# A change to a kernel

A Trainium2 kernel in raw Bass. Each change is traced through the code before it is run; then its result is given, and at the end why.

## The inputs

From the reference program:

~~~python
D_MODEL = 1024
BATCH = 1
SEQ = 512
DEPTH = 2
DEC_BATCH = 8
DEC_SEQ = 8
PAST_LEN = 2048
PAGE_SIZE = 128
N_EVEN = (DEPTH + 1) // 2
N_ODD = DEPTH // 2
RMS_EPS = 1e-6
D_A = D_MODEL // 2
POOL_WINDOWS = (2, 4, 8, 16)
POOL_GROUP = D_A // len(POOL_WINDOWS)
POOL_HIST = max(POOL_WINDOWS) - 1
H_B = 4
HD_B = 64
D_B = H_B * 2 * HD_B
Q_BLOCK = 128
D_C = D_MODEL // 2
CONV_W = 3
D_WINDOWS = ((128, 1), (512, 4), (2048, 16))
H_DG = 8
HD_D = 64
D_DG = H_DG * HD_D
D_FF = 4 * D_MODEL
D_IN_AB = D_A + 3 * D_B
D_IN_CD = 3 * D_C + 3 * len(D_WINDOWS) * D_DG
D_MIX_AB = D_A + D_B
D_MIX_CD = D_C + D_DG
kernel_name = "hybrid_pool_diffattn_shortconv_dilated_step"
_drawn_inputs = setup_inputs
def setup_inputs(seed: int = 0) -> dict:
    key = jax.random.key(seed)
    ks = jax.random.split(key, 24)
    f32 = jnp.float32
    n_pages = PAST_LEN // PAGE_SIZE
    n_pool = (DEC_BATCH * n_pages * 5) // 4
    def nrm(k, shape, scale=1.0):
        return jax.random.normal(k, shape, f32) * scale
    page_table = jax.random.permutation(ks[0], n_pool)[:DEC_BATCH * n_pages].reshape(DEC_BATCH, n_pages).astype(jnp.int32)
    d_bufs = [nrm(ks[1 + g], (N_ODD, DEC_BATCH, min(w, PAST_LEN), 2, H_DG, HD_D)) for g, (w, _) in enumerate(D_WINDOWS)]
    return {
        'x_prompt': nrm(ks[4], (BATCH, SEQ, D_MODEL)),
        'x_sample': nrm(ks[5], (DEC_BATCH, DEC_SEQ, D_MODEL)),
        'state_a_pool': nrm(ks[6], (N_EVEN, DEC_BATCH, POOL_HIST, D_A)),
        'cache_b_kv': nrm(ks[7], (N_EVEN, n_pool, PAGE_SIZE, 2, H_B, 2 * HD_B)),
        'state_c_conv': nrm(ks[8], (N_ODD, DEC_BATCH, CONV_W - 1, D_C)),
        'cache_d0_kv': d_bufs[0],
        'cache_d1_kv': d_bufs[1],
        'cache_d2_kv': d_bufs[2],
        'page_table': page_table,
        'norm_mix_g': 1.0 + nrm(ks[9], (DEPTH, D_MODEL), 0.05),
        'norm_mlp_g': 1.0 + nrm(ks[10], (DEPTH, D_MODEL), 0.05),
        'norm_out_g': 1.0 + nrm(ks[11], (D_MODEL,), 0.05),
        'w_in_ab': nrm(ks[12], (N_EVEN, D_MODEL, D_IN_AB), D_MODEL ** -0.5),
        'w_out_ab': nrm(ks[13], (N_EVEN, D_MIX_AB, D_MODEL), D_MIX_AB ** -0.5),
        'a_mix': nrm(ks[14], (N_EVEN, len(POOL_WINDOWS), POOL_GROUP, POOL_GROUP), POOL_GROUP ** -0.5),
        'a_scale': 1.0 + nrm(ks[15], (N_EVEN, D_A), 0.1),
        'b_lam': nrm(ks[16], (N_EVEN, 4, HD_B), 0.1),
        'b_subln_g': 1.0 + nrm(ks[17], (N_EVEN, 2 * HD_B), 0.05),
        'w_in_cd': nrm(ks[18], (N_ODD, D_MODEL, D_IN_CD), D_MODEL ** -0.5),
        'w_out_cd': nrm(ks[19], (N_ODD, D_MIX_CD, D_MODEL), D_MIX_CD ** -0.5),
        'c_conv_w': nrm(ks[20], (N_ODD, CONV_W, D_C), CONV_W ** -0.5),
        'w_up': nrm(ks[21], (DEPTH, D_MODEL, D_FF), D_MODEL ** -0.5),
        'w_down': nrm(ks[22], (DEPTH, D_FF, D_MODEL), D_FF ** -0.5),
    }
def setup_inputs(seed=0):
    import zlib
    import numpy as np
    out = dict(_drawn_inputs(seed))
    spreads = {}
    factors = {}
    for name, (base, spread) in spreads.items():
        noise = np.random.default_rng([zlib.crc32(name.encode()), seed]).standard_normal(out[name].shape)
        drawn = base * np.exp(spread * noise) if base else spread * noise
        out[name] = __import__('jax').numpy.asarray(drawn.astype(out[name].dtype))
    for name, factor in factors.items():
        out[name] = (out[name] * factor).astype(out[name].dtype)
    return out
~~~

## The kernel

This version passes the check below. Parts that the changes do not touch are left out, as marked.

~~~python
from contextlib import ExitStack, contextmanager
import numpy as np
import concourse.bass as bass
from concourse import mybir
F32 = mybir.dt.float32
F32R = mybir.dt.float32r
I32 = mybir.dt.int32
ALU = mybir.AluOpType
ACT = mybir.ActivationFunctionType
AX = mybir.AxisListType
ds = bass.ds
P = 128
D = 1024
KT_N = D // P
SEQ, NB, TS = 512, 8, 8
NS = NB * TS
N = SEQ + NS
NH = N // 2
# ... lines 19 to 23 left out
WIN, DIL = (128, 512, 2048), (1, 4, 16)
FF = 4 * D
T_AB, T_OA, T_M0 = 0, 16, 24
ROUNDS, MLP_T = 14, 68
T_CD = T_M0 + MLP_T
# ... lines 29 to 111 left out
def build(nc, a):
    with ExitStack() as ctx:
        sem = lambda name: ctx.enter_context(nc.semaphore(name))
        pp = [ctx.enter_context(nc.psum_tensor(f"pp{i}", [P, 1024], F32)) for i in range(4)]
        bank = [pp[i // 2][:, 512 * (i % 2):512 * (i % 2) + 512] for i in range(8)]
        halves = [pp[i][:, :].rearrange("p (h c) -> p h c", h=2)[:, :, 0:NH] for i in range(4)]
        acc = pp[0:2]
        acc_h = halves[0:2]
# ... lines 120 to 123 left out
        def at(name, word, words, dt=F32):
            assert word + words <= total, (name, word + words, total)
            return nc.alloc_sbuf_tensor_at(name, [P, words], dt, offset=base + 4 * word)
        def tiles(t, n, first=0):
            return t[:, first * N:(first + n) * N].rearrange("p (k n) -> p k n", n=N)
        W_X, W_A, W_B = 0, KT_N * N, 3 * KT_N * N
        W_RAW = W_B + 2 * KT_N * N
        W_W = W_RAW + 4096
        W_PROJ = W_W + 4096
        W_TMP = W_PROJ + 16 * N
        W_CONST = W_TMP + 6 * N
        W_G = W_CONST + NC_
        W_S = W_G + 64
# ... lines 137 to 140 left out
        ahk, alk, bhk, blk = (tiles(t, 8) for t in (a_hi, a_lo, b_hi, b_lo))
# ... lines 142 to 145 left out
        whi_v = [t[:, :].rearrange("p (k n) -> p k n", k=KT_N) for t in whi]
        wlo_v = [t[:, :].rearrange("p (k n) -> p k n", k=KT_N) for t in wlo]
        proj = at("proj", W_PROJ, 16 * N)
        pk = tiles(proj, 16)
        rnorm = at("rnorm", W_TMP, N)
        r_h = rnorm[:, :].rearrange("p (h c) -> p h c", h=2)
# ... lines 152 to 159 left out
        ident, ones = cc("ident"), cc("ones")
        G_MIX, G_MLP, G_OUT, G_SCALE, G_CONV, G_SUBLN, G_HEAD = 0, 16, 32, 40, 44, 56, 57
        W_V, W_K, W_Q, W_E = W_S, W_S + 2048, W_S + 3072, W_S + 6144
        W_QST = W_S + 7168
        W_STAT = W_TMP + 3 * N
# ... lines 165 to 169 left out
        kv_v = [t[:, :].rearrange("p (g v f) -> p g v f", g=4, v=2) for t in kvring]
# ... lines 171 to 173 left out
        q_s = qkv_s[:, :, 0:256].rearrange("p g (i n) -> p g i n", i=4)
        k_s = qkv_s[:, :, 256:512].rearrange("p g (i n) -> p g i n", i=4)
        v_s = qkv_s[:, :, 512:1024]
        e2 = [at(f"e{i}", W_E + 512 * i, 512) for i in range(2)]
        q_st = at("q_st", W_QST, 384)[:, :].rearrange("p (g i c) -> p g i c", g=3, i=4)
        neglam = at("neglam", W_QST + 384, 2)
        pages = nc.alloc_sbuf_tensor_at("pages", [1, P], I32, offset=base + 4 * (W_Q + 2928))
        lam_in = at("lam_in", W_E, 256)
        lam_t = at("lam_t", W_E + 256, 132)
        pt_l0 = [at(f"pt_l0{i}", W_K + 512 * i, 512) for i in range(2)]
# ... lines 184 to 195 left out
        orun0 = at("orun0", W_TMP + N, 1024)
        pool_a = at("pool_a", W_Q + 1024, 2 * 528)[:, :].rearrange("p (i c) -> p i c", i=2)
        pool_s = at("pool_s", W_Q + 1024 + 1056, 2 * 184)[:, :].rearrange("p (i b c) -> p i b c", i=2, b=NB)
        hist_f = at("hist_f", W_Q + 1024 + 1056 + 368, 480)[:, :].rearrange("p (g b c) -> p g b c", g=4, b=NB)
# ... lines 200 to 205 stand in the diff
        kt1 = at("kt1", W_B + 6144, 2048)[:, :].rearrange("p (i g n) -> p i g n", i=4, g=4)
        prod2 = [at(f"prod2{u}", W_B + 6144 + 512 * u, 512) for u in range(2)]
        qtok2 = at("qtok2", W_B + 7168, 512, F32R)
        qdup2 = at("qdup2", W_B + 6144 + 512, 512)
        qhi2, both2 = at("qhi2", W_B + 6144, 512, F32R), at("both2", W_B + 7808, NS, F32R)
        st2 = at("st2", W_B + 7680, P)
# ... lines 212 to 254 left out
        S_NEG, S_TMP, S_ALPHA, S_SUM, S_RUN, S_REC, S_COMB = 0, 9, 10, 19, 28, 32, 40
        samp0 = at("samp0", W_STAT, 512)
# ... lines 257 to 265 left out
        whi_ready, wlo_ready = sem("whi_ready"), sem("wlo_ready")
        tile_done, acc_free = sem("tile_done"), sem("acc_free")
        ahi_ready, a_ready = sem("ahi_ready"), sem("a_ready")
# ... lines 269 to 275 left out
        dve_step, pool_step = sem("dve_step"), sem("pool_step")
# ... lines 277 to 282 left out
        gains_q, qs_saved = sem("gains_or_q_ready"), sem("qs_saved")
        hist_ps, hist_done, rows_ps, rows_done, rows_out = (sem(n) for n in
            ("hist_ps", "hist_done", "rows_ps", "rows_done", "rows_out"))
# ... lines 286 to 292 left out
        S0 = {n: sem(f"sa0_{n}") for n in
              ("kv00", "kv01", "kv10", "kv11", "kv20", "kv21", "kv30", "kv31", "q", "kt_ps", "kt_a", "kt_d", "s", "neg", "e",
               "pt_ps", "pt", "o_ps", "o", "fin", "fin_ps", "fin_d")}
# ... lines 296 to 316 left out
        GO = (2, 1, 0)
# ... lines 318 to 327 left out
        NP, NB0 = NB // 2, 9
# ... lines 329 to 345 left out
        def each_pair(engine, body):
            body(0)
# ... lines 348 to 361 stand in the diff
                engine.wait_ge(semaphore, value)
        def keys_beside(j, i, keys, pages):
            if i < NB0 - 2:
# ... lines 365 to 381 stand in the diff
            src = a[f"cache_d{g}_kv"][0][b].rearrange("(i s) v h e -> i s v (h e)", s=DIL[g])[:, s_, kv, :]
            if kv == 0:
                if NK <= j < NK + 64:
                    eng.wait_ge(s1_kt_d, 1 + j - NK + 1)
                elif j >= NK:
                    eng.wait_ge(s1_kt_ps, 1 + j - NK + 1)
# ... lines 388 to 415 left out
        def _(sp):
            def unit(w, col, n, slot, wait=True):
                if wait:
                    sp.wait_ge(wlo_ready, 2 * n - 2)
                sp.dma_start(raw_v[slot].rearrange("p k j n -> p k (j n)"),
                             w.rearrange("(k p) n -> p k n", p=P)[:, :, ds(col, 256)]).then_inc(raw_loaded[slot], 16)
            def matrix(w, t0, n_tiles, first=0):
                if n_tiles // 4 - first == 1:
                    for s in range(2):
                        unit(w, 512 * first + 256 * s, t0 // 2 + 2 * first + s, s)
                    return
                with sp.Fori(first, n_tiles // 4) as i:
                    for s in range(2):
                        unit(w, i * 512 + 256 * s, i * 2 + t0 // 2 + s, s)
            def mlp_weights(L, t0, before_last=None):
# ... lines 431 to 449 left out
                with sp.Fori(1, 7) as i:
# ... lines 451 to 454 left out
                if before_last:
# ... lines 456 to 465 stand in the diff
                    for c in range(5):
                        n = 5 * T + c
# ... lines 468 to 470 left out
                        if c < 4:
                            src = k_buf[c][:, :] if kv == 0 else v_all[:, c, :]
                            v = out_p[0, 0].rearrange("t v h e -> t v (h e)")[:, kv, :]
                            if T == 0:
                                dst = v[P * c:P * c + P, :]
                            elif g == 0:
                                dst = v
                            elif g == 1:
                                dst = v.rearrange("(l r) f -> r l f", r=4)[c]
                            else:
                                dst = v.rearrange("(l c r) f -> c r l f", c=4, r=4)[c]
# ... lines 482 to 485 left out
                        else:
                            src = k_buf[c][0:NS, :] if kv == 0 else v_s[0:NS, g, :]
                            v = out_s[0].rearrange("b t v h e -> b t v (h e)")
                            dst = v[:, v.shape[1] - TS:, kv, :]
                        sp.dma_start(dst, src).then_inc(k_out[c] if kv == 0 else vout, 16)
            w_ab, w_oa = a["w_in_ab"][0], a["w_out_ab"][0]
# ... lines 492 to 496 left out
                             ).then_inc(s_x2[h], 16)
# ... lines 498 to 507 stand in the diff
            sp.dma_start(a_mix[:, :].rearrange("p (g d) -> p g d", g=4),
# ... lines 509 to 522 stand in the diff
            sp.wait_ge(S0["s"], NB0 * NP - 1)
            unit(w_oa, 256, T_OA // 2 + 1, 1)
            unit(w_oa, 512, T_OA // 2 + 2, 0)
            unit(w_oa, 768, T_OA // 2 + 3, 1)
# ... lines 527 to 589 left out
        def _(pe):
# ... lines 591 to 677 left out
            def token_major(T, k_tiles, v_tiles, g):
                for c in range(5):
                    for kv, (ps, done) in enumerate(((tk_ps, tk_done), (tv_ps, tv_done))):
                        bk = bank[4 + c % 2 + 2 * kv]
                        if c >= 2:
                            pe.wait_ge(done, 5 * T + c - 1)
                        rows = P if c < 4 else NS
                        for i in range(4):
                            tile = (k_tiles, v_tiles)[kv][:, i, :]
# ... lines 687 to 702 stand in the diff
                        pe.wait_ge(S["q"], j * 4 + 4)
# ... lines 704 to 745 stand in the diff
                    last = pe.matmul(out[:, 32 * b:32 * b + 32], orun[:, P * b:P * b + P], comb[:, b, :],
                                     start=True, stop=True)
                last.then_inc(fin_ps, 1)
            def transpose_x(k):
# ... lines 750 to 753 left out
                for t in range(5):
                    rows = P if t < 4 else NS
# ... lines 756 to 773 left out
            pe.transpose(bank[0][:, 0:57], gain_rows[0:57, :], ident[0:57, 0:57]).then_inc(gain_ps, 1)
            transpose_x(2)
            transpose_x(3)
            dense(lambda i: i, 1, ahk, alk, a_ready, 0, peel=True, before=opening)
            pe.wait_ge(s_hist, 32)
            for i in range(4):
# ... lines 780 to 792 stand in the diff
                h, qt = s // 4, s % 4
                if s >= 1:
                    pe.wait_ge(p_e, s)
                for m in range(2):
                    last = pe.matmul(P0_SCORES[:, 512 * m:512 * m + P * (qt + 1)],
                                     pk[64 * m:64 * m + 64, 4 + h, P * qt:P * qt + P],
# ... lines 799 to 855 left out
            def out_tile(T, ks, ready=None):
# ... lines 857 to 866 left out
                if ks[-1] == KT_N - 1:
                    last.then_inc(tile_done, 1)
            def mixed(k):
                pe.wait_ge(mix_lo, k + 1)
            def attended(k):
                pe.wait_ge(sub_l, k - 3)
                pe.wait_ge(b_ready, KT_N)
# ... lines 874 to 880 stand in the diff
# ... lines 881 to 1159 left out
        def _(dve):
# ... lines 1161 to 1164 left out
            def split_lo(G, q):
                j = q % 2
                dve.wait_ge(whi_ready, G * 4 + (q + 1))
                dve.tensor_tensor(wlo_v[j], raw_v[q // 2][:, :, j, :], whi_v[j].bitcast(F32),
                                  ALU.subtract).then_inc(wlo_ready, 1)
            def dense(group, n_groups, evac, post=None, peel=False, hook=None, static=False, last=False):
                def four(G, i):
                    for q in range(4):
                        dve.wait_ge(tile_done, G * 4 + (q + 1))
                        rooted = hook and q == 0 and isinstance(i, int) and i == 0
                        if rooted:
                            hook(G, q + 2)
                        evac(G, i, q)
                        if not (rooted or (last and q >= 2 and i == n_groups - 1)):
                            split_lo(*((G, q + 2) if q < 2 else (G + 1, q - 2)))
                        if post:
                            post(G, i, q)
                done = 0
                while done < n_groups and (static or n_groups - done == 1 or (peel and done == 0)):
                    four(group(done), done)
                    done += 1
                if done < n_groups:
                    with dve.Fori(done, n_groups) as i:
                        four(group(i), i)
# ... lines 1189 to 1196 left out
            def to_proj(group0=0):
                def evac(G, i, q):
                    dst = proj[:, ds(i * (4 * N) + (4 * group0 + q) * N, N)].rearrange("p (h c) -> p h c", h=2)
                    dve.tensor_tensor(dst, acc_h[q % 2], r_h, ALU.mult).then_inc(acc_free, 1)
                return evac
# ... lines 1202 to 1373 left out
            def token_major(T, g, parts=range(5)):
                for c in parts:
                    dve.wait_ge(tv_ps, 5 * T + c + 1)
                    if c == 0 and T:
# ... lines 1378 to 1395 stand in the diff
                        link(dve.tensor_tensor(sv, sv, mv[:, 0, ds(j * (-16) + 56, NS)], ALU.add))
                    if i == 0:
                        dve.tensor_reduce(neg(0), sb[:, 0:w], AX.X, ALU.max, negate=True).then_inc(S["neg"], 1)
                    else:
                        link(dve.tensor_reduce(tmp, sb[:, 0:w], AX.X, ALU.max, negate=True))
                        dve.wait_ge(S["neg"], j * NB0 + i)
                        dve.tensor_tensor(neg(i), tmp, neg(i - 1), ALU.min).then_inc(S["neg"], 1)
                def output(j, i):
                    al = stat[:, S_ALPHA + i:S_ALPHA + i + 1]
                    su = stat[:, S_SUM + i:S_SUM + i + 1]
                    run, o = stat[:, S_RUN + j:S_RUN + j + 1], orun[:, 2 * P * j:2 * P * j + 2 * P]
                    dve.wait_ge(S["o_ps"], j * NB0 + (i + 1))
                    at_least(dve, S["o"], j * NB0 + i)
                    if i == 0:
                        link(dve.tensor_copy(run, su))
                        dve.tensor_copy(o, OUTPUT).then_inc(S["o"], 1)
                    else:
# ... lines 1413 to 1430 stand in the diff
                    dve.tensor_copy(xk[:, k, :], pp[1 + k % 3][:, 0:N]).then_inc(x_ready, 1)
                if k == 1:
                    dve.wait_ge(gain_ps, 1)
                    dve.tensor_copy(gains[:, 0:57], bank[0][:, 0:57]).then_inc(gains_q, 1)
                    dve.wait_ge(gains_q, 1)
                    dve.tensor_scalar(dummy, ident[:, 0:1], 1.0, None, ALU.mult).then_inc(acc_free, 2)
# ... lines 1437 to 1440 left out
            def token_root():
# ... lines 1442 to 1446 left out
                dve.tensor_tensor(diag0[:, 0:SEQ].rearrange("p (t n) -> p t n", t=4),
                                  ident.unsqueeze(1).broadcast_to([P, 4, P]),
                                  r_tok0[:, 0:4].unsqueeze(2).broadcast_to([P, 4, P]), ALU.mult)
                dve.tensor_scalar(diag0[0:NS, SEQ:N], ident[0:NS, 0:NS], r_tok0[0:NS, 4:5], None,
                                  ALU.mult).then_inc(root_rows, 1)
            def row_root(G, q):
                dve.wait_ge(ms_ready, 1)
# ... lines 1454 to 1460 stand in the diff
            lt = lam_t[:, 0:128].rearrange("p (m d) -> p m d", m=2)
# ... lines 1462 to 1468 left out
            dve.tensor_scalar(gains[:, G_HEAD:G_HEAD + 1], gains[:, G_SUBLN:G_SUBLN + 1], 1.0 - LAM_INIT, None, ALU.mult)
# ... lines 1470 to 1481 stand in the diff
                nk = P * (qt + 1)
# ... lines 1483 to 1518 left out
            def combination(j0, j1):
# ... lines 1520 to 1523 left out
                dve.tensor_tensor(comb, cc("sel2").unsqueeze(1).broadcast_to([P, j1 - j0, 64]),
                                  rec.unsqueeze(2).broadcast_to([P, j1 - j0, 64]), ALU.mult).then_inc(S0["fin"], 1)
            def head_low(h):
                dve.wait_ge(sub_h, h + 1)
# ... lines 1528 to 1534 stand in the diff
            dve.wait_ge(S0["fin_ps"], 2)
# ... lines 1536 to 1538 left out
            last.then_inc(S0["fin_d"], 1)
# ... lines 1540 to 1836 left out
        def _(act):
            def split_hi(G, q, free=True):
                j = q % 2
                if j == 0:
                    late = 2 * (q < 2) * sum(G >= (t + MLP_T) // 4 for t in T_MLP) if isinstance(G, int) else 0
                    act.wait_ge(raw_loaded[q // 2], (G - late) * 16 + 16)
                act.activation(whi_v[j], raw_v[q // 2][:, :, j, :], ACT.Copy).then_inc(whi_ready, 1)
            def dense(group, n_groups, post=None, peel=False, hook=None, static=False, last=False):
                def four(G, i):
                    for q in range(4):
                        act.wait_ge(tile_done, G * 4 + (q + 1))
                        if not (last and q >= 2 and i == n_groups - 1):
                            split_hi(*((G, q + 2) if q < 2 else (G + 1, q - 2)))
                        if hook and q == 0 and isinstance(i, int) and i == 0:
                            hook()
                        if post:
                            post(G, i, q)
                done = 0
                while done < n_groups and (static or n_groups - done == 1 or (peel and done == 0)):
                    four(group(done), done)
                    done += 1
                if done < n_groups:
                    with act.Fori(done, n_groups) as i:
                        four(group(i), i)
# ... lines 1861 to 1998 left out
            def token_major(T, parts=range(5)):
                for c in parts:
                    act.wait_ge(tk_ps, 5 * T + c + 1)
                    if T > 1 and c == 4:
                        act.wait_ge(kout1[4], 16 * K1_STORES[T - 1][4])
# ... lines 2004 to 2033 stand in the diff
# ... lines 2034 to 2038 left out
            def square_x(n):
                h, t = n // 5, n % 5
                rows = P if t < 4 else NS
# ... lines 2042 to 2046 left out
                act.activation(square0[0:rows, :], x_tok[0:rows, t, 512 * h:512 * h + 512], ACT.Square,
                               accum_out=sums0[0:rows, h, t:t + 1]).then_inc(r0_sums, 1)
# ... lines 2049 to 2063 left out
            act.activation(r_tok0, r_tok0, ACT.Sqrt).then_inc(sqrt_ready, 1)
# ... lines 2065 to 2072 stand in the diff
                nk = P * (qt + 1)
# ... lines 2074 to 2076 left out
                for m in range(2):
                    last = act.activation(e4[u][m][:, 0:nk], P0_SCORES[:, 512 * m:512 * m + nk], ACT.Exp,
                                          bias=neg0[:, u, m:m + 1], accum_out=sum0[:, u, m:m + 1])
# ... lines 2080 to 2086 left out
            def prompt_work(m):
# ... lines 2088 to 2104 left out
            def prompt_square(n):
                act.wait_ge(p_o, n + 1)
                act.activation(square_h, o_0[:, n // 4, P * (n % 4):P * (n % 4) + P], ACT.Square,
                               accum_out=sums_h[:, n:n + 1]).then_inc(sub_sq, 1)
            def head_high(h):
                act.wait_ge(sub_t, h + 1)
                act.activation(ohk[:, 4 + h, 0:SEQ], HEADS[h], ACT.Copy,
                               scale=gains[:, G_HEAD:G_HEAD + 1]).then_inc(sub_h, 1)
# ... lines 2113 to 2119 stand in the diff
            act.activation(o_sq, o_0[:, :, SEQ:N], ACT.Square).then_inc(ss_sq, 1)
# ... lines 2121 to 2129 left out
            def group_exp(it, bk):
                g, c, par, heads, keys = items1[it]
# ... lines 2132 to 2251 left out
        def _(pool):
            steps = Tally()
# ... lines 2254 to 2256 left out
            def sum_squares(f, n=KT_N):
                for k in range(n):
                    pool.wait_ge(xsq_ready, 8 * f + k - 7)
                    src = zbuf[:, N * (k % 2):N * (k % 2) + N]
                    if k == 0:
                        pool.wait_ge(ms_ready, f)
                        pool.tensor_copy(sqsum[:, :], src).then_inc(sqs_done, 1)
                    else:
                        pool.wait_ge(sqs_done, 8 * f + k - 8)
                        pool.tensor_tensor(sqsum[:, :], sqsum[:, :], src, ALU.add).then_inc(sqs_done, 1)
# ... lines 2267 to 2274 stand in the diff
                    for u in range(2):
                        for hf in range(2):
                            if j or u or hf:
                                pool.wait_ge(S0["q"], j * 4 + 2 * u + hf)
                            at_ = 16 * u + 8 * hf
# ... lines 2280 to 2288 stand in the diff
                if e >= 2:
                    pool.wait_ge(s1_s, last_of(e - 2) + 1)
                for hf in range(2):
                    pool.tensor_copy(q_st1[e % 2][64 * hf:64 * hf + 64, groups, :, 8 * hf:8 * hf + 8],
                                     q_s[64 * hf:64 * hf + 64, groups, :, 8 * b:8 * b + 8]).then_inc(s1_q, 1)
                    pool.wait_ge(s1_q, 2 * e + hf + 1)
            def copy(dst, src):
                pool.dma_start(dst, src).then_inc(outs[3], 16)
            pool.memset(sqsum[:, 0:32], 0.0)
            pool.memset(q_st0, 0.0)
            pool.memset(q_st, 0.0).then_inc(q_zero, 1)
# ... lines 2300 to 2306 stand in the diff
                u = pk[:, g, 0:SEQ]
                us = pk[:, g, SEQ:N].rearrange("p (b c) -> p b c", b=NB)
# ... lines 2309 to 2320 left out
                pool.tensor_scalar(ms, ms, 1.0 / w, None, ALU.mult)
# ... lines 2322 to 2331 stand in the diff
                o = o_0[:, h, 0:SEQ].rearrange("p (t n) -> p t n", t=4)
# ... lines 2333 to 2431 left out
    for name, shape in _SHAPES:
# ... lines 2433 to 2437 left out
~~~

## The check

Each version is built for the chip and then run in the instruction-level simulator with its race detector on. The run must end, and the outputs must be finite and agree with the reference within bounds. A version can fail by a data race, a semaphore race, a deadlock, NaN or inf, wrong values, a read of memory that it has not written, or a refusal by the build. The simulator fills memory that was never written with NaN and refuses most reads of bytes that still belong to an earlier tile.

## Change 1, to the kernel above

~~~diff
--- before.py
+++ after.py
@@ -200,6 +200,10 @@
         q_st0 = at("q_st0", W_B + 8704, P)[:, :].rearrange("p (g i c) -> p g i c", g=1, i=4)
         staged = [[q_st[:, 0:1, :, :], q_st[:, 1:2, :, :]], [q_st[:, 2:3, :, :], q_st0]]
         kt_sa = [t[:, :].rearrange("p (i g n) -> p i g n", i=4, g=4) for t in kt_l0]
+        early_k, early_v = ([at(f"early_{n}{i}", W_B + o + 2048 * i, 2048)[:, :].rearrange("p (g f) -> p g f", g=4)
+                             for i in range(2)] for n, o in (("k", 0), ("v", 4096)))
+        kt_early = [at("kt_early0", W_V, 2048)[:, :].rearrange("p (i g n) -> p i g n", i=4, g=4),
+                    at("kt_early1", W_PROJ + 12 * N, 2048)[:, :].rearrange("p (i g n) -> p i g n", i=4, g=4)]
         NK, NV = 5, 7
         kring1 = [at(f"kring1{i}", W_B + 512 * i, 512) for i in range(NK)]
         vring1 = [at(f"vring1{i}", W_B + 512 * (NK + i), 512) for i in range(NV)]
@@ -348,14 +352,22 @@
             with engine.Fori(1, NP - 1) as j:
                 body(j)
             body(NP - 1)
-        SCORES, WEIGHTS, OUTPUT = bank[2], bank[3], bank[6][:, 0:2 * P]
+        EARLY = NB0 - 1
+        AB_TILES = (4, 5, 6, 7, 0, 1, 2, 3) + tuple(range(8, 16))
+        EARLY_STEPS = [(0, i) for i in range(EARLY)]
+        LATER_STEPS = [(0, EARLY)] + [(j, i) for j in range(1, NP) for i in range(NB0)]
+        early = lambda j, i: j == 0 and i < EARLY
+        SCORES, OUTPUT = (bank[2], bank[7]), bank[6][:, 0:2 * P]
+        WEIGHTS = (bank[3], bank[6][:, 2 * P:4 * P])
+        keys_bank = lambda j, i, p: bank[(4 if early(j, i) else 0) + p % 2]
+        keys_buffer = lambda j, i: (kt_early if early(j, i) else kt_sa)[i % 2]
         P0_SCORES, P0_WEIGHTS, P0_OUTPUT = pp[2], bank[7], bank[7][:, 0:P]
         HEADS = (bank[7], bank[5], bank[7], bank[5])
         def chunks(i):
             return ((0, P, 0), (P, P, 1)) if i < NB0 - 1 else ((0, NS, None),)
         def beside(m, first, stage, last):
             for s in range(last + 1):
-                if m == first + 7 * s // 4:
+                if m == first + 7 + 5 * s // 4:
                     stage(s)
         def at_least(engine, semaphore, value):
             if not isinstance(value, int) or value > 0:
@@ -365,17 +377,31 @@
                 keys(j, i + 1, pages)
             elif i == NB0 - 1 and j < NP - 1:
                 keys(j + 1, 0, pages)
+        def page_of(eng, j, i, p):
+            return eng.value_load(pages[0:1, ds(j * 32 + (16 * (p // 2) + 2 * i + p % 2), 1)], min_val=0,
+                                  max_val=a["cache_b_kv"].shape[1] - 1)
+        def load_early(eng, i, v):
+            if i >= 2 and v:
+                eng.wait_ge(S0["o_ps"], i - 1)
+            elif i >= 2:
+                eng.wait_ge(S0["kt_ps"], 4 * (i - 1))
+            for p in range(4):
+                page = page_of(eng, 0, i, p)
+                eng.dma_start((early_v if v else early_k)[i % 2][:, p, :],
+                              a["cache_b_kv"][0][ds(page, 1), :, v, :, :].rearrange("o t h e -> (o t) (h e)")
+                              ).then_inc(S0[f"kv{2 * v + i % 2}{p // 2}"], 16)
         def load_block(eng, j, i):
-            if i >= 4 or not isinstance(j, int) or j:
+            if isinstance(j, int) and j == 1 and i < 4:
+                eng.wait_ge(*((S0["kt_ps"], 4 * EARLY), (S0["o_ps"], EARLY), (tile_done, T_AB + 16), (tile_done, T_AB + 16))[i])
+            else:
                 eng.wait_ge(S0["o_ps"], j * NB0 + (i - 3 if i >= 4 else i - 4))
             for p in range(4):
-                page = eng.value_load(pages[0:1, ds(j * 32 + (16 * (p // 2) + 2 * i + p % 2), 1)], min_val=0,
-                                      max_val=a["cache_b_kv"].shape[1] - 1)
+                page = page_of(eng, j, i, p)
                 eng.dma_start(kvring[i % 4][:, 1024 * p:1024 * p + 1024],
                               a["cache_b_kv"][0][ds(page, 1)].rearrange("o t v h e -> (o t) (v h e)")
                               ).then_inc(S0[f"kv{i % 4}{p // 2}"], 16)
         def loaded(j, i):
-            return (2 * j + i // 4 + 1) * 32
+            return (2 * j + 2 + i // 4 + 1) * 32
         def load_page(eng, kv, j):
             g, b, cols = STEPS[PAGE_STEP[j]]
             s_ = cols[j - PAGE0[PAGE_STEP[j]]]
@@ -456,10 +482,13 @@
                     before_last()
                 down_four(7, 1)
             def cache_blocks():
-                def pair(j):
-                    for i in range(2 if isinstance(j, int) and j == 0 else 0, NB0 - 1):
+                for i in range(4, EARLY):
+                    load_block(sp, 1, i)
+                with sp.Fori(2, NP) as j:
+                    for i in range(EARLY):
                         load_block(sp, j, i)
-                each_pair(sp, pair)
+            def ab_unit(n):
+                unit(w_ab, (512, 768, 0, 256, 1024, 1280, 1536, 1792)[n], n, n % 2, wait=(n >= 2))
             def store_tokens(T, out_p, out_s, g):
                 k_buf, k_out = (k_tok1, kout1) if T else (k_tok, kout)
                 for kv, done in ((0, tk_done), (1, tv_done)):
@@ -498,10 +527,10 @@
             sp.dma_start(con[:, 0:P], a["consts"][:, 0:P]).then_inc(s_const, 16)
             half_x(0)
             sp.wait_ge(s_const, 16)
-            unit(w_ab, 0, 0, 0, wait=False)
+            ab_unit(0)
             sp.wait_ge(s_x2[0], 32)
             half_x(1)
-            unit(w_ab, 256, 1, 1, wait=False)
+            ab_unit(1)
             sp.dma_start(con[:, P:NC_], a["consts"][:, P:NC_]).then_inc(s_rest, 16)
             sp.dma_start(lam_in[:, :], a["b_lam"][0].rearrange("a d -> (a d)").partition_broadcast(P)).then_inc(s_lam, 16)
             sp.dma_start(hist_tok[0:120, :], a["state_a_pool"][0].rearrange("b t c -> (b t) c")).then_inc(s_hist, 16)
@@ -509,14 +538,28 @@
                          a["a_mix"][0].rearrange("g c d -> c g d")).then_inc(s_hist, 16)
             sp.dma_start(pages[0:1, :], a["page_table"].rearrange("(o b) n -> o (b n)", o=1)).then_inc(s_page, 16)
             sp.wait_ge(s_page, 16)
-            load_block(sp, 0, 0)
-            load_block(sp, 0, 1)
-            matrix(w_ab, T_AB, 16, first=1)
+            for i in range(2):
+                load_early(sp, i, 0)
+                load_early(sp, i, 1)
+            ab_unit(2)
+            ab_unit(3)
+            load_early(sp, 2, 0)
+            ab_unit(4)
+            load_early(sp, 3, 0)
+            for i in range(2, EARLY):
+                load_early(sp, i, 1)
+                if i + 2 < EARLY:
+                    load_early(sp, i + 2, 0)
+                if i in (3, 5, 7):
+                    ab_unit(5 + (i - 3) // 2)
+            load_block(sp, 1, 0)
+            load_block(sp, 1, 1)
             sp.wait_ge(rows_done, 1)
             sp.dma_start(a["new_pool_prompt"][0, 0], e2[0][49:64, :]).then_inc(rows_out, 16)
             sp.dma_start(a["new_pool_sample"][0][:, 7:15, :], e2[0][NS:P, :]).then_inc(rows_out, 16)
+            load_block(sp, 1, 2)
+            load_block(sp, 1, 3)
             store_tokens(0, a["new_bkv_prompt"], a["new_bkv_sample"], 0)
-            sp.wait_ge(tile_done, T_AB + 16)
             cache_blocks()
             sp.wait_ge(S0["s"], NB0 * NP - 2)
             unit(w_oa, 0, T_OA // 2, 0)
@@ -687,16 +730,19 @@
                             src = proj_cols(tile[:, 0:SEQ], g, c) if c < 4 else tile[:, SEQ:N]
                             last = pe.transpose(bk[0:rows, P * i:P * i + P], src, ident)
                         last.then_inc(ps, 1)
-            def sample_attention(other_work):
+            def sample_attention(steps, other_work):
                 S = S0
                 def keys(j, i, pages):
                     for p in pages:
                         if p % 2 == 0:
-                            pe.wait_ge(S[f"kv{i % 4}{p // 2}"], loaded(j, i))
+                            if early(j, i):
+                                pe.wait_ge(S[f"kv{i % 2}{p // 2}"], (i // 2 + 1) * 32)
+                            else:
+                                pe.wait_ge(S[f"kv{i % 4}{p // 2}"], loaded(j, i))
                         at_least(pe, S[("kt_a", "kt_d")[p % 2]], j * 16 + (2 * i + p // 2))
+                        src = early_k[i % 2][:, p, :] if early(j, i) else kv_v[i % 4][:, p, 0, :]
                         for t in range(4):
-                            last = pe.transpose(bank[p % 2][:, P * t:P * t + P],
-                                                kv_v[i % 4][:, p, 0, P * t:P * t + P], ident)
+                            last = pe.transpose(keys_bank(j, i, p)[:, P * t:P * t + P], src[:, P * t:P * t + P], ident)
                         last.then_inc(S["kt_ps"], 1)
                 def scores(j, i):
                     if i == 0:
@@ -704,42 +750,51 @@
                     if i < NB0 - 1:
                         pe.wait_ge(S["kt_a"], j * 16 + (2 * i + 2))
                         pe.wait_ge(S["kt_d"], j * 16 + (2 * i + 2))
+                    elif j == 0:
+                        pe.wait_ge(qs_saved, 2)
                     for u in range(2):
                         for t in range(4):
-                            keys_ = kt_sa[i % 2][:, t, 2 * u:2 * u + 2, :] if i < NB0 - 1 else k_s[:, 0, t, :]
-                            last = pe.matmul(SCORES[32 * t:32 * t + 32, 0:2 * P if i < NB0 - 1 else NS],
+                            keys_ = keys_buffer(j, i)[:, t, 2 * u:2 * u + 2, :] if i < NB0 - 1 else k_s[:, 0, t, :]
+                            last = pe.matmul(SCORES[early(j, i)][32 * t:32 * t + 32, 0:2 * P if i < NB0 - 1 else NS],
                                              staged[u][j % 2][:, 0, t, :], keys_, start=(u == 0), stop=(u == 1))
                     last.then_inc(S["s"], 1)
                 def weights(j, i):
                     pe.wait_ge(S["e"], j * NB0 + (i + 1))
+                    if early(j, i) and i:
+                        pe.wait_ge(S["o"], i)
                     for n, (at_, _, _) in enumerate(chunks(i)):
-                        last = pe.transpose(WEIGHTS[:, P * n:P * n + P], e2[i % 2][:, at_:at_ + P], ident)
+                        last = pe.transpose(WEIGHTS[early(j, i)][:, P * n:P * n + P], e2[i % 2][:, at_:at_ + P], ident)
                     last.then_inc(S["pt_ps"], 1)
                 def values(j, i):
                     pe.wait_ge(S["pt"], j * NB0 + (i + 1))
                     at_least(pe, S["o"], j * NB0 + i)
                     parts = chunks(i)
                     for u in range(2):
+                        if early(j, i):
+                            pe.wait_ge(S[f"kv{2 + i % 2}{u}"], (i // 2 + 1) * 32)
                         for n, (_, w, p) in enumerate(parts):
-                            v = v_s[0:NS, 0, :] if p is None else kv_v[i % 4][:, 2 * u + p, 1, :]
+                            v = (v_s[0:NS, 0, :] if p is None else early_v[i % 2][:, 2 * u + p, :] if early(j, i)
+                                 else kv_v[i % 4][:, 2 * u + p, 1, :])
                             for t in range(4):
                                 last = pe.matmul(OUTPUT[32 * t:32 * t + 32, P * u:P * u + P],
                                                  pt_l0[i % 2][0:w, P * n + 32 * t:P * n + 32 * t + 32],
                                                  v[:, P * t:P * t + P], start=(n == 0), stop=(n == len(parts) - 1))
                     last.then_inc(S["o_ps"], 1)
-                keys(0, 0, (0, 1, 2, 3))
-                for j in range(NP):
-                    for i in range(NB0):
-                        scores(j, i)
-                        keys_beside(j, i, keys, (0, 1))
-                        if i:
-                            values(j, i - 1)
-                        elif j:
-                            values(j - 1, NB0 - 1)
-                        keys_beside(j, i, keys, (2, 3))
-                        other_work(NB0 * j + i)
-                        weights(j, i)
-                values(NP - 1, NB0 - 1)
+                if steps == EARLY_STEPS:
+                    keys(0, 0, (0, 1, 2, 3))
+                for j, i in steps:
+                    scores(j, i)
+                    keys_beside(j, i, keys, (0, 1))
+                    if i and (j, i) != LATER_STEPS[0]:
+                        values(j, i - 1)
+                    elif j:
+                        values(j - 1, NB0 - 1)
+                    keys_beside(j, i, keys, (2, 3))
+                    other_work(NB0 * j + i)
+                    weights(j, i)
+                if steps == EARLY_STEPS:
+                    ab_tile(T_AB + 12)
+                values(*steps[-1])
             def sample_finish(out, orun, comb, fin, fin_ps):
                 pe.wait_ge(fin, 1)
                 for b in range(NB):
@@ -780,13 +835,24 @@
                 last = pe.transpose(bank[6][:, P * i:P * i + 120], hist_tok[0:120, P * i:P * i + P],
                                     ident[0:120, 0:120])
             last.then_inc(hist_ps, 1)
-            pe.wait_ge(acc_free, 2 + T_AB + 4)
+            def ab_tile(T):
+                pe.wait_ge(wlo_ready, T + 1)
+                pe.wait_ge(acc_free, T + 1)
+                for k in range(KT_N):
+                    for n, (w, m) in enumerate(((whi_v, ahk), (whi_v, alk), (wlo_v, ahk))):
+                        for h in range(2):
+                            last = pe.matmul(acc_h[T % 2][:, h, :], w[T % 2][:, k, :], m[:, k, NH * h:NH * h + NH],
+                                             start=(k == 0 and n == 0), stop=(k == KT_N - 1 and n == 2))
+                last.then_inc(tile_done, 1)
+            pe.wait_ge(hist_done, 1)
+            sample_attention(EARLY_STEPS, lambda m: ab_tile(T_AB + 4 + m))
             for i in range(4):
                 last = pe.transpose(bank[7][:, P * i:P * i + P], pk[:, i, N - P:N], ident)
             last.then_inc(rows_ps, 1)
-            dense(lambda i: i + 1, 3, ahk, alk, a_ready, 0)
+            for T in range(T_AB + 13, T_AB + 16):
+                ab_tile(T)
             pe.wait_ge(acc_free, 2 + T_AB + 16)
-            pe.wait_ge(hist_done, 1)
+            pe.wait_ge(S0["o"], EARLY)
             pe.wait_ge(rows_done, 1)
             token_major(0, pk[:, 8:12, :], pk[:, 12:16, :], 0)
             def prompt_scores(s):
@@ -874,7 +940,7 @@
             pe.wait_ge(gains_q, 2)
             pe.wait_ge(tk_done, 5)
             pe.wait_ge(tv_done, 5)
-            sample_attention(prompt_work)
+            sample_attention(LATER_STEPS, prompt_work)
             out_tile(T_OA, (0,), mixed)
             combine_samples(1)
             head_columns(3)
@@ -1378,18 +1444,18 @@
                         dve.wait_ge(vout, 16 * V_STORES[T - 1])
                     dst, rows = (v_all[:, c, :], P) if c < 4 else (v_s[0:NS, g, :], NS)
                     dve.tensor_copy(dst, bank[6 + c % 2][0:rows, :]).then_inc(tv_done, 1)
-            def sample_attention(orun, stat, other_work):
+            def sample_attention(steps, orun, stat, other_work):
                 S = S0
                 neg = lambda i: stat[:, S_NEG + i:S_NEG + i + 1]
                 tmp = stat[:, S_TMP:S_TMP + 1]
                 def keys(j, i, pages):
                     for p in pages:
                         dve.wait_ge(S["kt_ps"], j * 32 + (4 * i + p + 1))
-                        dve.tensor_copy(kt_sa[i % 2][:, :, p, :], bank[1].rearrange("p (i n) -> p i n", i=4)
-                                        ).then_inc(S["kt_d"], 1)
+                        dve.tensor_copy(keys_buffer(j, i)[:, :, p, :],
+                                        keys_bank(j, i, p).rearrange("p (i n) -> p i n", i=4)).then_inc(S["kt_d"], 1)
                 def maximum(j, i):
                     dve.wait_ge(S["s"], j * NB0 + (i + 1))
-                    sb, w = SCORES, 2 * P if i < NB0 - 1 else NS
+                    sb, w = SCORES[early(j, i)], 2 * P if i < NB0 - 1 else NS
                     if i == NB0 - 1:
                         sv = sb[:, 0:NS]
                         mv = cc("selfm").rearrange("p (g n) -> p g n", g=3)
@@ -1413,18 +1479,20 @@
                         link(dve.scalar_tensor_tensor(out=run, in0=run, scalar=al, in1=su, op0=ALU.mult, op1=ALU.add))
                         dve.scalar_tensor_tensor(out=o, in0=o, scalar=al, in1=OUTPUT, op0=ALU.mult,
                                                  op1=ALU.add).then_inc(S["o"], 1)
-                keys(0, 0, (1, 3))
-                for j in range(NP):
-                    for i in range(NB0):
-                        maximum(j, i)
-                        keys_beside(j, i, keys, (1,))
-                        if i:
-                            output(j, i - 1)
-                        elif j:
-                            output(j - 1, NB0 - 1)
-                        keys_beside(j, i, keys, (3,))
-                        other_work(NB0 * j + i)
-                output(NP - 1, NB0 - 1)
+                if steps == EARLY_STEPS:
+                    keys(0, 0, (1, 3))
+                for j, i in steps:
+                    maximum(j, i)
+                    keys_beside(j, i, keys, (1,))
+                    if i and (j, i) != LATER_STEPS[0]:
+                        output(j, i - 1)
+                    elif j:
+                        output(j - 1, NB0 - 1)
+                    keys_beside(j, i, keys, (3,))
+                    other_work(NB0 * j + i)
+                if steps == EARLY_STEPS:
+                    ab_result(T_AB + 12)
+                output(*steps[-1])
             for k in range(KT_N + 1):
                 if k < KT_N:
                     dve.wait_ge(xt_ps, k + 1)
@@ -1454,7 +1522,7 @@
                 link(dve.tensor_copy(rnorm[:, :], pp[2][:, 0:N]))
                 split_lo(G, q)
             token_root()
-            dense(lambda i: i, 1, to_proj(), peel=True, hook=row_root)
+            dense(lambda i: i, 1, to_proj(1), peel=True, hook=row_root)
             dve.wait_ge(s_rest, 16)
             dve.wait_ge(s_lam, 16)
             lv = lam_in[:, :].rearrange("p (m s d) -> p m s d", m=2, s=2)
@@ -1470,12 +1538,19 @@
             dve.wait_ge(hist_ps, 1)
             dve.tensor_copy(hist_f.rearrange("p g b c -> p g (b c)"),
                             bank[6].rearrange("p (g w) -> p g w", g=4)[:, :, 0:120]).then_inc(hist_done, 1)
+            dve.wait_ge(acc_free, 2 + T_AB + 4)
+            dve.tensor_scalar(proj[:, 4 * N:8 * N], proj[:, 4 * N:8 * N], 0.125, None, ALU.mult).then_inc(gains_q, 1)
+            def ab_result(T):
+                if T_AB + 6 <= T + 1 < T_AB + 16:
+                    split_lo((T + 1) // 4, (T + 1) % 4)
+                dve.wait_ge(tile_done, T + 1)
+                dst = pk[:, AB_TILES[T - T_AB], :].rearrange("p (h c) -> p h c", h=2)
+                dve.tensor_tensor(dst, acc_h[T % 2], r_h, ALU.mult).then_inc(acc_free, 1)
+            sample_attention(EARLY_STEPS, orun0, samp0, lambda m: ab_result(T_AB + 4 + m))
             dve.wait_ge(rows_ps, 1)
             dve.tensor_copy(e2[0][:, :], bank[7]).then_inc(rows_done, 1)
-            dense(lambda i: i + 1, 2, to_proj(1))
-            dense(lambda i: i + 3, 1, to_proj(3), last=True)
-            dve.wait_ge(acc_free, 2 + T_AB + 16)
-            dve.tensor_scalar(proj[:, 4 * N:8 * N], proj[:, 4 * N:8 * N], 0.125, None, ALU.mult).then_inc(gains_q, 1)
+            for T in range(T_AB + 13, T_AB + 16):
+                ab_result(T)
             token_major(0, 0)
             def prompt_stage(s):
                 qt, u = s % 4, s % 2
@@ -1528,7 +1603,7 @@
                 dve.scalar_tensor_tensor(out=olk[:, 4 + h, 0:SEQ], in0=HEADS[h], scalar=head_gain,
                                          in1=ohk[:, 4 + h, 0:SEQ].bitcast(F32), op0=ALU.mult,
                                          op1=ALU.subtract).then_inc(sub_l, 1)
-            sample_attention(orun0, samp0, prompt_work)
+            sample_attention(LATER_STEPS, orun0, samp0, prompt_work)
             dve.wait_ge(S0["o"], NB0 * NP)
             combination(NP - 1, NP)
             head_low(1)
@@ -2004,30 +2079,34 @@
                     rows = P if c < 4 else NS
                     act.activation((k_tok1 if T else k_tok)[c][0:rows, :], bank[4 + c % 2][0:rows, :],
                                    ACT.Copy).then_inc(tk_done, 1)
-            def sample_attention(stat, other_work):
+            def sample_attention(steps, stat, other_work):
                 S = S0
                 def keys(j, i, pages):
                     for p in pages:
                         act.wait_ge(S["kt_ps"], j * 32 + (4 * i + p + 1))
-                        act.activation(kt_sa[i % 2][:, :, p, :], bank[0].rearrange("p (i n) -> p i n", i=4),
+                        act.activation(keys_buffer(j, i)[:, :, p, :],
+                                       keys_bank(j, i, p).rearrange("p (i n) -> p i n", i=4),
                                        ACT.Copy).then_inc(S["kt_a"], 1)
-                keys(0, 0, (0, 2))
-                for j in range(NP):
-                    for i in range(NB0):
-                        keys_beside(j, i, keys, (0,))
-                        neg, w = stat[:, S_NEG + i:S_NEG + i + 1], 2 * P if i < NB0 - 1 else NS
-                        act.wait_ge(S["neg"], j * NB0 + (i + 1))
-                        at_least(act, S["pt_ps"], j * NB0 + i)
-                        act.activation(e2[i % 2][:, 0:w], SCORES[:, 0:w], ACT.Exp, bias=neg,
-                                       accum_out=stat[:, S_SUM + i:S_SUM + i + 1]).then_inc(S["e"], 1)
-                        if i:
-                            act.activation(stat[:, S_ALPHA + i:S_ALPHA + i + 1],
-                                           stat[:, S_NEG + i - 1:S_NEG + i], ACT.Exp, bias=neg, scale=-1.0)
-                        keys_beside(j, i, keys, (2,))
-                        act.wait_ge(S["pt_ps"], j * NB0 + (i + 1))
-                        n, rows = len(chunks(i)), P if i < NB0 - 1 else NS
-                        act.activation(pt_l0[i % 2][0:rows, 0:P * n], WEIGHTS[0:rows, 0:P * n],
-                                       ACT.Copy).then_inc(S["pt"], 1)
+                if steps == EARLY_STEPS:
+                    keys(0, 0, (0, 2))
+                for j, i in steps:
+                    keys_beside(j, i, keys, (0,))
+                    neg, w = stat[:, S_NEG + i:S_NEG + i + 1], 2 * P if i < NB0 - 1 else NS
+                    act.wait_ge(S["neg"], j * NB0 + (i + 1))
+                    at_least(act, S["pt_ps"], j * NB0 + i)
+                    act.activation(e2[i % 2][:, 0:w], SCORES[early(j, i)][:, 0:w], ACT.Exp, bias=neg,
+                                   accum_out=stat[:, S_SUM + i:S_SUM + i + 1]).then_inc(S["e"], 1)
+                    if i:
+                        act.activation(stat[:, S_ALPHA + i:S_ALPHA + i + 1],
+                                       stat[:, S_NEG + i - 1:S_NEG + i], ACT.Exp, bias=neg, scale=-1.0)
+                    keys_beside(j, i, keys, (2,))
+                    if steps == EARLY_STEPS:
+                        other_work(i)
+                    act.wait_ge(S["pt_ps"], j * NB0 + (i + 1))
+                    n, rows = len(chunks(i)), P if i < NB0 - 1 else NS
+                    act.activation(pt_l0[i % 2][0:rows, 0:P * n], WEIGHTS[early(j, i)][0:rows, 0:P * n],
+                                   ACT.Copy).then_inc(S["pt"], 1)
+                    if steps != EARLY_STEPS:
                         other_work(NB0 * j + i)
             for m, n in enumerate(("norm_mix_g", "norm_mlp_g")):
                 act.dma_start(gain_rows[16 * m:16 * m + 16, :],
@@ -2065,8 +2144,13 @@
             dense(lambda i: i, 1, peel=True)
             act.wait_ge(lam_d, 1)
             act.activation(lam_t[:, 130:132], lam_t[:, 128:130], ACT.Exp).then_inc(lam_e, 1)
-            dense(lambda i: i + 1, 2)
-            dense(lambda i: i + 3, 1, last=True)
+            def ab_weights(T):
+                if T_AB + 6 <= T < T_AB + 16:
+                    act.wait_ge(tile_done, T - 1)
+                    split_hi(T // 4, T % 4)
+            sample_attention(EARLY_STEPS, samp0, lambda m: ab_weights(T_AB + 5 + m))
+            for T in range(T_AB + 13, T_AB + 16):
+                ab_weights(T)
             token_major(0)
             def prompt_exp(s):
                 qt, u = s % 4, s % 2
@@ -2113,7 +2197,7 @@
             act.wait_ge(rows_out, 32)
             act.wait_ge(kout[0], 16)
             act.wait_ge(kout[1], 16)
-            sample_attention(samp0, prompt_work)
+            sample_attention(LATER_STEPS, samp0, prompt_work)
             split_hi(T_OA // 4, 1)
             act.activation(dummy_a, ident[:, 0:1], ACT.Sqrt)
             act.wait_ge(S0["fin_d"], 1)
@@ -2267,8 +2351,7 @@
             def save_samples(g, qb, kb):
                 pool.tensor_copy(q_s[:, g, :, :], pk[:, qb:qb + 4, SEQ:N]).then_inc(qs_saved, 1)
                 pool.tensor_copy(k_s[:, g, :, :], pk[:, kb:kb + 4, SEQ:N]).then_inc(qs_saved, 1)
-            def stage_queries():
-                pool.wait_ge(qs_saved, 2)
+            def stage_queries(pairs):
                 def stage(j):
                     if j >= 2:
                         pool.wait_ge(S0["s"], NB0 * (j - 1))
@@ -2280,9 +2363,9 @@
                             pool.tensor_copy(staged[u][j % 2][64 * hf:64 * hf + 64, :, :, at_:at_ + 8],
                                              q_s[64 * hf:64 * hf + 64, 0:1, :, 8 * (2 * j + u):8 * (2 * j + u) + 8]
                                              ).then_inc(S0["q"], 1)
-                for j in range(NP):
+                for j in pairs:
                     stage(j)
-                pool.wait_ge(S0["q"], 4 * NP)
+                pool.wait_ge(S0["q"], 4 * (pairs[-1] + 1))
             def stage_group(e):
                 b, gi = e % 8, e // 8
                 groups = slice(0, 3) if gi == 1 else slice(1, 2)
@@ -2300,7 +2383,13 @@
             pool.wait_ge(q_zero, 1)
             copy(a["new_pool_sample"][0][:, 0:7, :], a["state_a_pool"][0][:, 8:15, :])
             link(pool.memset(pool_a[:, :, 0:16], 0.0))
+            pool.wait_ge(gains_q, 2)
+            pool.tensor_copy(q_s[:, 0, :, :], pk[:, 4:8, SEQ:N]).then_inc(qs_saved, 1)
+            pool.wait_ge(qs_saved, 1)
+            stage_queries((0, 1))
             pool.wait_ge(hist_done, 1)
+            pool.wait_ge(acc_free, 2 + T_AB + 12)
+            pool.tensor_copy(k_s[:, 0, :, :], pk[:, 8:12, SEQ:N]).then_inc(qs_saved, 1)
             pool.wait_ge(rows_ps, 1)
             for g in range(4):
                 w = 2 << g
@@ -2322,10 +2411,8 @@
                 link(pool.tensor_scalar(m[:, 16 + w - 1:528], m[:, 16 + w - 1:528], 1.0 / w, None, ALU.mult))
                 pool.tensor_tensor(us, ms, us, ALU.subtract)
                 pool.tensor_tensor(u, m[:, 16:528], u, ALU.subtract).then_inc(pm_ready, 1)
-            pool.wait_ge(gains_q, 2)
-            save_samples(0, 4, 8)
             pool.wait_ge(pm_ready, 4)
-            stage_queries()
+            stage_queries((2, 3))
             def normalize(h):
                 if h == 0:
                     pool.wait_ge(sub_i, 1)
~~~

### Trace

1. Hunks in order.
- 200: new names `early_k`, `early_v` at `W_B`+0..8192, `kt_early` at `W_V` and `W_PROJ+12N`.
- 348: step lists; early scores go to bank 7, early weights to bank 6 columns 256:512, early keys to banks 4/5; `beside` becomes `first + 7 + 5*s//4`.
- 365: `page_of`, `load_early`; new waits in `load_block` for pair 1; `loaded` gains 2.
- 456/498/509: SP order; weight units are permuted by `ab_unit`.
- 687/704/780/874: PE runs (0,0..7) beside tiles 4..11, then tile 12, values, rows, tiles 13..15.
- 1378 to 1528: DVE likewise, with `ab_result`; query scaling moves up.
- 2004 to 2113: ACT likewise, with `ab_weights`.
- 2267 to 2322: Pool saves q and k separately and stages in two halves.

2. Is the column permutation matched? Units 0,1 load columns 512 and 768, so T=0..3 are column tiles 4..7. `to_proj(1)` at i=0 writes `(4+q)*N`, tiles 4..7. Units 2,3 load columns 0 and 256, so T=4..7 go through `AB_TILES` to 0..3. From T=8 on it is the identity. Scaling `proj[:, 4*N:8*N]` waits `acc_free` 2+4, which four evacuations give. The contents agree.

3. Raw-slot reuse: unit n waits `wlo_ready` 2n-2. After the first dense block DVE has split tiles 0..5 (6). `ab_result(5)` splits 6, `ab_result(T)` splits T+1, up to 15. ACT splits 6 at m=1 after `tile_done` 5, and 13..15 after the loop. Split T+1 overwrites the weights of T-1; ACT's wait is `tile_done` >= T for it, and DVE waits ACT's `whi_ready`. Raw counts: T=6 needs `raw_loaded[1]` 32 (units 1,3); T=14 needs 64 (units 1,3,5,7). Right.

4. Can SP's order block a cycle? K2 waits `kt_ps` 4 (keys 0), unit 4 waits 6, K3 waits 8. V2 waits `o_ps` 1, K4 waits 12, V3 `o_ps` 2, K5 16, unit 5 waits `wlo_ready` 8 (tile 7, split at m=2). ACT first needs unit 5 for tile 10 at m=5. K6 needs keys(4), issued at step 3, and is used at step 5. Unit 6 needs 10 (tile 9, at m=4) and is used for tile 12 at m=7. V7 needs `o_ps` 6, values(5) at step 6; unit 7 needs 12 (tile 11, m=6) and serves tile 14 after the loop. Each need comes later than its supply.

5. Compute cycle at step m: PE does scores, keys, values(m-1), tile 4+m, weights(m). Tile 4+m needs `acc_free` 5+m, the evacuation of tile 2+m, and `wlo_ready` 5+m, split in `ab_result(3+m)`. DVE's split of 5+m waits ACT `ab_weights(5+m)`, which waits `tile_done` 4+m, that is tile 3+m. ACT places it before its `pt_ps` wait, so weights(m), behind tile 4+m, is not needed first. At the end, `ab_result(12)` splits 13, which ACT gives after weights(7) and its copy; PE issued weights(7) before tile 12. No cycle.

6. DMA counts: early K goes to `kv0x`/`kv1x`, V to `kv2x`/`kv3x`, four rounds of 32 each: 128. Pair 1, i=0: `loaded` = (2+2+0+1)*32 = 160 = 128+32; i=4: 192; pair 2: 224. Could a later DMA fill an earlier count? K2 starts after keys(0) passed its 32 on both halves; V2 after values(0) did. Pair 1's loads start after `kt_ps` 32 for slot 0, and after `o_ps` 8 for the others. So no wait is met by mixed transfers.

7. Buffer reuse: K i waits `kt_ps` 4(i-1), the end of keys(i-2); V i waits `o_ps` i-1, values(i-2). `load_block(1, i>=4)` waits 9+i-3: for i=4, 10 = values(1,0). For j=2, i=0 it is 14 = values(1,4), the last user of slot 0. The offset of `kvring` is left out; the waits match `early_k` under slot 0 and `early_v` under slot 1, and SP passes `o_ps` 8 before slots 1..3.

8. Bank 6 holds OUTPUT and early WEIGHTS. The Trainium skill's page "PSUM — Partial Sum Buffer" says different engines on one bank and quadrant collide even at disjoint columns. PE weights(i) waits `S["o"]` i, so DVE output(i-1) has finished. ACT reads after `pt_ps`; values(i) waits `pt` i+1; DVE reads after `o_ps`. Every pair is serialized. Does the transpose's clearing of bits harm an accumulation? Each values group finishes before the next weights, and starts again with n=0. No.

9. Bank 7: scores(i+1) follows weights(i), which waited `e` i+1; `e` followed `neg`, so DVE's maximum is over too. Rows transposes follow values(7), which waited `pt` 8. Banks 4/5: `kt_a`/`kt_d` gate each overwrite. Their earlier reader, the `rnorm` copy, precedes `hist_done`, which PE now awaits. Token-major reaches bank 6 after `S0["o"]` 8. Clean.

10. `kt_early1` lies under proj tiles 12..15, first written by `ab_result(12)`. DVE has waited `tile_done` 13, behind scores(0,7) on PE; the MATMULs complete in program order. `kt_early0` lies on `W_V`; the v copies come after token-major, behind scores(6). The early storage of `hist_tok` is left out, but its transposes precede `hist_done` and the `gains_q` 2 that releases Pool's `q_s` write. `e2[0]`: rows copy follows weights(6); ACT's next use follows `rows_out` 32. `lam_t` begins at word 256 of that buffer, while the early exponential writes 0:256.

11. Queries: Pool waits `gains_q` 2, saves, and stages 0 and 1 to `q`=8; scores(0,0) needs 4. `k_s` is copied at `acc_free` 14, twelve results, so tiles 8..11 exist; scores(0,8) waits `qs_saved` 2. Stage 2 waits `s` 9, all of pair 0, before overwriting buffer 0. The wait `4 * (pairs[-1] + 1)` gives 8, then 16.

12. Seam: LATER starts at (0,8). It skips values(7) and output(7), already run by `steps[-1]`. Keys(1,0) need `kt_a` 16 and get it from the eight early steps; `kt_ps` continues from 32. At (1,0), values(0,8) runs. ACT's `pt_ps` 8 holds. Banks 0..3 are free by `acc_free` 18.

13. `beside`: LATER calls it with m = 8..35. Stage 0 needs first+7 >= 8, so first >= 1. For s=15 the step is first+25, before first+26. The bodies of `prompt_work` and their `first` values are left out, and so is any step number fixed in them; nothing printed shows a lost stage. The values are distinct per s, as 0,1,2,3,5,6.

14. Operands: `ab_tile` writes two 288-column halves, one bank each. Early K/V and key tiles are F32 like `q_st`. Every new buffer is filled by DMA or copy before its read. No Pool instruction touches PSUM.

15. Nothing printed fails. The riskiest new access is early WEIGHTS sharing bank 6 with OUTPUT, closed by `pe.wait_ge(S["o"], i)` and by `pe.wait_ge(S["pt"], ...)` before values. What remains open is the unseen step schedule of the prompt work under the new `beside`, where a mismatch would end in deadlock. A pass is forecast.

Verdict before the run: it passes the check (chance of passing: 77 in 100).

### Result

The version passed the check. It also gave the right result on a Trainium2 chip.

## Why change 1 passed

A near version failed with a data race:

~~~text
PsumBankConflict: PSUM bank conflict (core 0): PE WRITE(pp3) and the earlier DVE READ(pp3) both use PSUM bank 6, partitions 0-31, and nothing orders them: the earlier instruction is DVE instruction #53 and engine PE is only synchronized with DVE instructions through #51.
Prior Instruction I-15173 : DVE TensorCopy wait:S[dve_step]>=9 out=[dt.float32@orun0_103_set:[[1024, 128], [1, 256]]] in=[dt.float32@pp3_set:[[1024, 128], [1, 256]]]  update:S[sa0_o]++1
[cut]
~~~

From that version to this one:

~~~diff
--- before.py
+++ after.py
@@ -761,4 +761,6 @@
                 def weights(j, i):
                     pe.wait_ge(S["e"], j * NB0 + (i + 1))
+                    if early(j, i) and i:
+                        pe.wait_ge(S["o"], i)
                     for n, (at_, _, _) in enumerate(chunks(i)):
                         last = pe.transpose(WEIGHTS[early(j, i)][:, P * n:P * n + P], e2[i % 2][:, at_:at_ + P], ident)
~~~

The riskiest place is PSUM bank 6. The change sets `WEIGHTS = (bank[3], bank[6][:, 2 * P:4 * P])` beside `OUTPUT` in `bank[6][:, 0:2 * P]`. So PE's early weights transposes write the bank from which DVE's `output` reads. In step i PE issues values(i-1), tile 4+i and weights(i), while DVE may still be in output(i-1). `pe.wait_ge(S["e"], j * NB0 + (i + 1))` and the tile's `acc_free` wait do not cover that read. `if early(j, i) and i: pe.wait_ge(S["o"], i)` does: `S["o"]` reaches i only when output(i-1) ends.

The near version lacks just this wait. Its message names a PE write and an earlier DVE TensorCopy from pp3 to orun0, counted on `sa0_o`, in bank 6. That is `dve.tensor_copy(o, OUTPUT)` of output(0), instruction #53, with PE synchronized only through #51. The PE writer is not printed; the added wait makes it likely the transposes of weights(1).

The rule comes from the message and from the Trainium skill's PSUM page: engines must be kept apart per bank and quadrant, even on disjoint columns. The other direction holds through `S["pt"]` before values and `S["o_ps"]` before output. With both, no pair of these accesses in bank 6 is left unordered; the version passed, and the chip result was also right.

The trace in hindsight. The forecast was right. Step 8 decided it: it found early WEIGHTS and OUTPUT in bank 6 and closed the pair by `S["o"]`, exactly the line the near version lacks. The counts hold on recount: 128 early increments, then waits of 160, 192 and 224; `acc_free` 14 for twelve results; `o_ps` 10 and 14 for the ring. Step 13 rested on the left-out bodies of `prompt_work`, and step 7 on the left-out offset of `kvring`; the pass settles both for the simulator, and the correct chip run shows no harm from either.

To carry over. When a change puts one engine's PSUM output into free columns of a bank that another engine reads, check that the writer waits for the completion of that read, since disjoint columns of one bank and quadrant still collide.
